# A change to a kernel

A Trainium2 kernel in raw Bass. Each change is traced through the code before it is run; then its result is given, and at the end why.

## The inputs

From the reference program:

~~~python
D_MODEL = 1024
BATCH = 1
SEQ = 256
DEPTH = 2
DEC_BATCH = 8
DEC_SEQ = 8
PAST_LEN = 1024
PAGE_SIZE = 128
N_A = DEPTH // 2
N_B = DEPTH - N_A
GLA_HEADS = 4
GLA_DK = D_MODEL // 2
GLA_DV = D_MODEL
GLA_DKH = GLA_DK // GLA_HEADS
GLA_DVH = GLA_DV // GLA_HEADS
GLA_GATE_RANK = 16
GLA_GATE_TAU = 16.0
GLA_CHUNK = 64
GLA_IN = 2 * GLA_DK + 2 * GLA_DV + GLA_GATE_RANK
FOX_HEADS = 8
FOX_HD = D_MODEL // FOX_HEADS
FOX_DIM = FOX_HEADS * FOX_HD
FOX_BLOCK_Q = 128
FOX_BF_MIN = 2.0
FOX_BF_MAX = 12.0
KV_OUT = 2 * FOX_DIM + FOX_HEADS
N_EXPERTS = 64
TOP_K = 8
N_GROUPS = 8
TOPK_GROUPS = 4
D_EXPERT = 256
D_SHARED = 256
ROUTED_SCALE = 2.5
EXPERT_BLOCK = 128
DEEPNORM_ALPHA = (2 * DEPTH) ** 0.25
DEEPNORM_BETA = (8 * DEPTH) ** -0.25
LN_EPS = 1e-5
RMS_EPS = 1e-6
kernel_name = 'yoco_gla_fox_moe_decoder_step'
~~~

The reference program's inputs, by name, type and shape:

~~~text
x_prompt: float32 [1, 256, 1024]
x_sample: float32 [8, 8, 1024]
c_prompt: float32 [1, 1024]
c_sample: float32 [8, 1024]
state_gla: float32 [1, 8, 4, 128, 256]
cache_k: float32 [80, 128, 8, 128]
cache_v: float32 [80, 128, 8, 128]
cache_logf: float32 [80, 128, 8]
page_table: int32 [8, 8]
gla_w_in: float32 [1, 1024, 3088]
gla_w_a2: float32 [1, 16, 512]
gla_b_a: float32 [1, 512]
gla_norm_g: float32 [1, 256]
gla_w_o: float32 [1, 1024, 1024]
kv_w_mod: float32 [1024, 2048]
kv_b_mod: float32 [2048]
kv_w: float32 [1024, 2056]
fox_b_f: float32 [8]
fox_w_q: float32 [1, 1024, 1024]
fox_w_o: float32 [1, 1024, 1024]
ada_w: float32 [2, 1024, 6144]
ada_b: float32 [2, 6144]
ln_g: float32 [2, 2, 1024]
ln_b: float32 [2, 2, 1024]
router_w: float32 [2, 1024, 64]
router_bias: float32 [2, 64]
exp_w_gate: float32 [2, 64, 1024, 256]
exp_w_up: float32 [2, 64, 1024, 256]
exp_w_down: float32 [2, 64, 256, 1024]
sh_w_gate: float32 [2, 1024, 256]
sh_w_up: float32 [2, 1024, 256]
sh_w_down: float32 [2, 256, 1024]
~~~

## The kernel

This version passes the check below. Parts that the changes do not touch are left out, as marked.

~~~python
from contextlib import ExitStack
import concourse.bass as bass
import numpy as np
from concourse import mybir
F32 = mybir.dt.float32
I32 = mybir.dt.int32
ALU = mybir.AluOpType
ACT = mybir.ActivationFunctionType
AX = mybir.AxisListType.X
ds = bass.ds
P = 128
D = 1024
KT = D // P
SEQ, DB, DT = 256, 8, 8
# ... lines 15 to 23 left out
FH, HD = 8, 128
PAGES, PAGE = 8, 128
PAST = PAGES * PAGE
CTX = PAST + DT
# ... lines 28 to 53 left out
    def __init__(self, sem, name, banks, jobs, fixed={}):
# ... lines 55 to 87 left out
        self.eng, self.sem, self.base, self.n = eng, sem, 0, 0
# ... lines 89 to 93 left out
    def run(self, ins):
        self.do(ins)
        self.settle()
class WeightRing:
    def __init__(self):
        self.pos, self.loads, self.owner, self.items = 0, [0] * UNITS, [None] * UNITS, {}
    def take(self, key, units, freed_by, loads=1):
# ... lines 101 to 110 left out
        self.items[key] = (u, self.loads[u], list(waits.values()))
# ... lines 112 to 118 left out
GROUPS = 2 * DB
# ... lines 120 to 152 left out
def hybrid_trunk_step(nc, W, O):
    ctx = ExitStack()
    sems = {}
    def sem(name):
        if name not in sems:
            sems[name] = ctx.enter_context(nc.semaphore(name))
        return sems[name]
    def sb(name, shape, dt=F32):
        return ctx.enter_context(nc.sbuf_tensor(name, shape, dt))
    def scratch(name, shape, dt=F32):
# ... lines 163 to 165 left out
    with ctx:
# ... lines 167 to 184 left out
        before = sb("before", [P, P])
# ... lines 186 to 207 left out
        pages = sb("pages", [1, DB * PAGES], I32)
# ... lines 209 to 214 left out
        stat = sb("stat", [P, 64])
        moment = sb("moment", [P, 3, 4])
        psum = [ctx.enter_context(nc.psum_tensor(f"bank{i}", [P, 512], F32)) for i in range(8)]
# ... lines 218 to 299 left out
        pT = carve(PAGES * P, PAGES, P)
# ... lines 301 to 319 left out
        own_bias = u[:, 2, :].rearrange("p (h n) -> p h n", n=P)
        key_bias = [m[:, :, :].rearrange("p a b -> p (a b)")[:, 0:PAST] for m in (mscale, mshift)]
        new_bias = mscale[:, 1, 0:2 * DB * DT].rearrange("p (g t) -> p g t", t=DT)
        sc = [ln_flat[:, 0:CTX], ring[:, 8, 0:CTX]]
# ... lines 324 to 330 stand in the diff
            return ring[:, unit:unit + 2, :].rearrange("p a (c n) -> p (a c) n", n=512)
        def key_page(j):
            return ring[:, 4 + j // 2, j % 2 * D:(j % 2 + 1) * D]
        def value_page(j):
            return ring[:, j // 2, j % 2 * D:(j % 2 + 1) * D]
        def state_of(t):
            return (upto64, after64, group64, 2) if t < ST else (upto8, after8, group8, 8)
        def sample_ada(b):
            return int(1 <= b <= ADA_IN_SAMPLE - 2)
        moe_pe = ["router_full", "selT_full", "order_full"] + ["sh_gu_full", "sh_turned", "sh_down_full"] * 3 + ["over_turned"]
# ... lines 341 to 354 stand in the diff
        events = {
            "pe_event": ["c_turned", "alr_full"] + ["z_full"] * 3
            + ["dec_full", "qdT_full", "kdT_full", "att_full", "upd_full", "o_full", "upd_full"] * 2
            + ["dec_full", "qdT_full", "kdT_full", "att_full"] + ["upd_full"] * (DB - 1) + ["o_full", "upd_full"]
            + moe_pe + ["lf_full", "f_full", "fT_full"] + fox_pe + moe_pe,
            "act_event": ["c_silu", "cT_ready", "alrT_ready"] + ["z_log_ready"] * 3
            + ["e_ready", "e_end_ready", "qdT_ready", "rms_ready"] * 3 + moe_act + ["lf_log_ready"] + fox_act + moe_act,
# ... lines 362 to 367 left out
            + ["kem_ready"] + sum([["kem_ready"] * (b < DB - 1) + ["sup_ready"] + ["ada_added"] * sample_ada(b)
                                   for b in range(DB)], []) + moe_dve + ["lf_neg_ready", "lf_ready", "f_ready", "fT_ready"] + fox_dve + moe_dve,
# ... lines 370 to 376 left out
        def wait(eng, event, n):
            eng.wait_ge(sem(owner_of[event]), counts[event][n - 1])
# ... lines 379 to 389 left out
        plan_jobs += [("fox_wo", j, t) for t in range(3) for j in range(2)]
        plan_jobs += [("comb", 1, t) for t in range(3)]
        lin = BankRing(sem, "lin", [0, 1, 5], plan_jobs,
                       {**{("w_in", j, t): 2 for j in range(GLA_FIRST, W_IN_N // 512) for t in range(3)},
                        **{("fox_wo", j, t): (2 * t + j) % 3 for j in range(2) for t in range(3)}})
# ... lines 395 to 410 left out
        s_full, v_used, fo_full = sem("s_full"), sem("v_used"), sem("fo_full")
# ... lines 412 to 511 left out
        def _(sp):
            def free_units(key):
                for s, n in wr.items[key][2]:
                    sp.wait_ge(s, n)
                return wr.items[key][0]
            def load_ada(n):
                unit = free_units(("ada", n))
                w = W["ada_w"][n] if n < 24 else W["kv_w_mod"][n - 24]
                b = W["ada_b"][n // 12] if n < 24 else W["kv_b_mod"]
                j = n % 12
                sp.dma_start(ring[:, unit:unit + 2, :].rearrange("p a n -> p (a n)"), w).then_inc(unit_full[unit], 16)
                if n >= 4:
                    adas.wait_drained(sp, n - 4)
                off = b.offset + j * 512
                sp.dma_start(ada_bias[:, n % 4, :],
                             dram(b, off, [[P, 4], [0, 32], [1, P]])).then_inc(sem(f"ada_bias{n % 4}"), 16)
            def load_linear(key, ap, j):
                unit = free_units(key)
                sp.dma_start(ring[:, unit:unit + 2, :].rearrange("p a n -> p (a n)"), ap[j]).then_inc(unit_full[unit], 16)
            def load_shared(l):
                stage = f"moe{l}"
                turn.wait_full(sp, (stage, 1, 1))
                for t in range(2):
                    sp.wait_ge(sem(f"u_stored{t}"), 16 * (l + 1))
                sp.wait_ge(sem("u_ready"), 3 * (stages.index(stage) + 1))
                for dst, w in ((sh_gate, W["sh_w_gate"]), (sh_up, W["sh_w_up"])):
                    sp.dma_start(dst, w[l].rearrange("(p c) n -> p c n", c=KT)).then_inc(sem("shared_loaded"), 16)
                sp.wait_ge(sem("ln_done"), 3 * (2 * l + 1))
                sp.dma_start(sh_down[:, :, :], W["sh_w_down"][l].rearrange("(f p) n -> p f n", f=2))\
                  .then_inc(sem("shared_loaded"), 16)
            def load_expert(l, e, s):
                sp.dma_start(ring[:, 3 * s:3 * s + 2, :].rearrange("p a n -> p (a n)"),
                             W["exp_w"][l, ds(e, 1)].rearrange("o p n -> p (o n)")[:, 0:2 * UNIT])\
                  .then_inc(unit_full[3 * s], 16)
            def load_down(l, e, s):
                sp.dma_start(ring[:, 3 * s + 2, :],
                             W["exp_w"][l, ds(e, 1)].rearrange("o p n -> p (o n)")[:, 2 * UNIT:3 * UNIT])\
                  .then_inc(unit_full[3 * s + 2], 16)
            def load_experts(l):
                for e in range(3):
                    free_units(("gate_up", l, e))
                    load_expert(l, e, e)
                    free_units(("down", l, e))
# ... lines 555 to 557 left out
                def steady(e, s):
                    sp.wait_ge(h_full, e + (base - 2))
                    load_expert(l, e, s)
                    sp.wait_ge(y_full, e + (base - 2))
                    load_down(l, e, s)
                with sp.Fori(1, NE // 3) as i:
# ... lines 564 to 589 stand in the diff
            for j in range(GLA_FIRST):
                load_linear(("w_in", j), W["gla_w_in"], j)
                for _ in range(ADA_AFTER[j]):
                    load_ada(n)
                    n += 1
            for j in range(GLA_FIRST, W_IN_N // 512):
                load_linear(("w_in", j), W["gla_w_in"], j)
            for n in range(n, ADA_N):
                if n >= ADA_N - 2:
                    load_linear(("gla_wo", n - ADA_N + 2), W["gla_w_o"], n - ADA_N + 2)
                load_ada(n)
            load_experts(0)
            for j in range(4):
                load_linear(("kv", j), W["kv_w"], j)
# ... lines 604 to 613 stand in the diff
            run = Steps(pool, sem("pool_step"))
            def triangle(out, compare, base, pattern, cm, fill=0.0):
                run.run(pool.affine_select(out=out, in_=out, pattern=pattern, compare_op=compare, fill=fill,
                                           base=base, channel_multiplier=cm))
# ... lines 618 to 635 left out
            pool.indirect_dma_start(
                out=mgate[0:DB * PAGES, 0, :], out_offset=None,
                in_=W["cache_logf"].rearrange("n r h -> n (r h)"),
# ... lines 639 to 651 left out
            for m, w in ((after64, 64), (upto64, 64), (after8, 8), (upto8, 8)):
                size = m.shape[1] // w
# ... lines 654 to 660 left out
            for m, w in ((group64, 64), (group8, 8)):
                size = m.shape[1]
# ... lines 663 to 706 left out
            def experts(l):
# ... lines 708 to 727 left out
                for e in range(60, 64):
                    one(e, e % 3, last=(e >= 61))
# ... lines 730 to 736 left out
            def gather_over(l, j):
                done = sem(f"pool_over{l}")
                col = pool.value_load(ov_idx[0:1, ds(j, 1)], min_val=0, max_val=1023)
                with pool.If(col < 512):
                    col = pool.value_load(ov_idx[0:1, ds(j, 1)], min_val=0, max_val=BLOCKS * NE - 1)
                    pool.tensor_copy(xi[:, 1:2], xidx[:, ds(col, 1)]).then_inc(done, 1)
                    pool.tensor_copy(yi[:, 1:2], yidx[:, ds(col, 1)]).then_inc(done, 1)
# ... lines 744 to 794 left out
            def fetch_bias(b, s):
                rows = bias_d.rearrange("(s i b) n -> s b i n", s=2, i=4)[s, ds(b, 1)].rearrange("o i n -> (o i) n")
                pool.dma_start(key_bias[s][0:P:GAP, :], rows.unsqueeze(1).to_broadcast([4, DT, PAST]))\
                    .then_inc(sem(f"bias_fetched{s}"), 16)
            def fetch_values(b, s):
                pool.dma_start(vn[0:DT, s, :], O["v_sample"][ds(b, 1)].rearrange("o t h d -> (o t) (h d)")
# ... lines 801 to 811 stand in the diff
            experts(1)
            overflow(1)
        SI = {s: n for n, s in enumerate(stages)}
        def u_ready(eng, stage, t):
            eng.wait_ge(sem("u_ready"), 3 * SI[stage] + t + 1)
        @block.scalar
        def _(act):
# ... lines 819 to 821 left out
            act.dma_start(ln[0:1, 0, :], W["c_prompt"]).then_inc(sem("c_loaded"), 16)
            act.dma_start(ln[1:9, 0, :], W["c_sample"]).then_inc(sem("c_loaded"), 16)
            act.dma_start(page_col[:, :], W["page_table"].rearrange("b (n o) -> (b n) o", o=1))\
# ... lines 825 to 840 left out
            def load_norm(l, sub):
                for i, w in enumerate((W["ln_g"], W["ln_b"])):
# ... lines 843 to 854 left out
            def std_tile(n, t):
                r = tile_rows(t)
                act.wait_ge(sem("var_ready"), 3 * n + t + 1)
                act.activation(moment[0:r, t, 2:3], moment[0:r, t, 1:2], ACT.Sqrt, bias=eps[0:r, 0:1])\
# ... lines 859 to 867 left out
            for t in range(2):
                act.dma_start(x[:, t, :], W["x_prompt"][0, t * P:(t + 1) * P, :]).then_inc(sem("x_loaded"), 16)
            act.dma_start(x[0:64, 2, :], W["x_sample"].rearrange("b t d -> (b t) d")).then_inc(sem("x_loaded"), 16)
            act.dma_start(w_small[:, :, 0:RANK], W["gla_w_in_rest"][0].rearrange("p (c n) -> p c n", c=KT)).then_inc(small, 16)
            act.dma_start(w_a2[:, :], W["gla_w_a2"][0]).then_inc(small, 16)
            turn.wait_full(act, ("lf",))
            act.copy(lf_pages[:, 0, :].rearrange("p (j h b) -> p h b j", j=PAGES, h=FH),
                     psum[turn.bank(("lf",))][:, :].rearrange("p (h b j) -> p h b j", h=FH, b=DB))\
               .then_inc(turn.is_free(("lf",)), 1)
            act.dma_start(b_a[:, :], row(W["gla_b_a"], GD)).then_inc(small, 16)
            act.dma_start(norm_g[:, :], row(W["gla_norm_g"], GV)).then_inc(small, 16)
            act.dma_start(b_f[:, :], row(W["fox_b_f"], FH)).then_inc(small, 16)
            act.dma_start(pages[:, :], W["page_table"].rearrange("(o b) n -> o (b n)", o=1)).then_inc(small, 16)
# ... lines 881 to 898 left out
            for j in range(GLA_FIRST):
# ... lines 900 to 911 left out
                if j == 0:
# ... lines 913 to 916 left out
                    act.dma_start(r_bias[:, :], row(W["router_bias"][0], NE)).then_inc(sem("router_loaded"), 16)
# ... lines 918 to 923 left out
            def load_state(b):
                act.dma_start(state[b].rearrange("p (h e) -> p h e", h=GH),
                              W["state_gla"][0, b].rearrange("h d e -> d h e")).then_inc(sem(f"state_loaded{b}"), 16)
            for t in range(3):
# ... lines 928 to 931 left out
                act.activation(kd[0:r, :], psum[0][0:r, :], ACT.Exp, scale=-1.0).then_inc(signal("e_ready"), 1)
                act.activation(e_end[0:r, :], psum[1][0:r, :], ACT.Exp)
                act.activation(egT[:, :, 0:groups], decay[:, 0:GH * groups].rearrange("p (h g) -> p h g", h=GH),
                               ACT.Exp).then_inc(signal("e_end_ready"), 1)
# ... lines 936 to 1067 left out
            def load_over_weights(l, j):
                col = act.value_load(ov_idx[0:1, ds(j, 1)], min_val=0, max_val=1023)
                with act.If(col < 512):
                    e = act.value_load(ov_e[0:1, ds(j, 1)], min_val=0, max_val=NE - 1)
                    act.dma_start(ring[:, 3:6, :].rearrange("p a n -> p (a n)"),
                                  W["exp_w"][l, ds(e, 1)].rearrange("o p n -> p (o n)")).then_inc(sem(f"over_w{l}"), 16)
# ... lines 1074 to 1099 left out
            act.dma_start(w_small[:, :, 0:FH], W["kv_w_rest"][0].rearrange("p (c n) -> p c n", c=KT))\
# ... lines 1101 to 1105 left out
            for (j, t), slot in KV_SLOTS:
# ... lines 1107 to 1111 left out
                if (j, t) == (3, 0):
                    wait(act, "lf_neg_ready", 1)
                    run.run(act.activation(lf_t[:, :, :], lf_t[:, :, :], ACT.Exp))
                    act.activation(lf_t[:, :, :], lf_t[:, :, :], ACT.Ln, bias=ones[:, 0:1])\
# ... lines 1116 to 1146 left out
            for h in range(FH):
                lin.wait_full(act, ("w_q", h))
                act.activation(qT[:, h, :], psum[lin.bank(("w_q", h))][:, 0:TOK], ACT.Copy, scale=HD ** -0.5)\
                   .then_inc(lin.is_free(("w_q", h)), 1)
            wait(act, "table_full", 4)
            load_mod(2, mgate, "gate_a", 1, sem("gate_loaded"))
            act.dma_start(w_small[:, :, :], W["router_w"][1].rearrange("(p c) n -> p c n", c=KT))\
               .then_inc(sem("router_loaded"), 16)
            act.dma_start(r_bias[:, :], row(W["router_bias"][1], NE)).then_inc(sem("router_loaded"), 16)
            for n in range(4):
                act.wait_ge(sem(f"kv_out{n}"), 32)
# ... lines 1158 to 1164 stand in the diff
                    act.wait_ge(fo_full, g - 1)
                for half in range(2):
                    wait(act, "pt_full", 5 * (g // 2) + 2 * (g % 2) + half + 1)
                    act.copy(probsT[g % 2][:, 4 * half:4 * half + 4, :].rearrange("p a b -> p (a b)"),
                             psum[5 - half][:, :]).then_inc(signal("pt_act"), 1)
            def prompt_exponents(g):
                nk = P * (g % 2 + 1)
                wait(act, "p_max_ready", g + 1)
                act.activation(p_sc[:, 0:nk], p_sc[:, 0:nk], ACT.Exp, bias=stat[:, 52:53],
                               accum_out=stat[:, 56:57]).then_inc(signal("p_exp_ready"), 1)
            def prompt_turned(g):
                n = g % 2 + 1
                wait(act, "p_turned", g + 1)
                act.copy(p_T[:, 0:n, :], psum[6][:, SEQ:SEQ + n * P].rearrange("p (a n) -> p a n", n=P))\
                   .then_inc(signal("p_T_ready"), 1)
            def prompt_out(g):
                h, qt = divmod(g, 2)
# ... lines 1182 to 1197 stand in the diff
            load_norm(1, 0)
            moe_front(1)
            experts(1)
            overflow(1)
# ... lines 1202 to 1213 left out
        def _(dve):
            run = Steps(dve, sem("dve_step"))
# ... lines 1216 to 1218 left out
            def add_ada(n):
# ... lines 1220 to 1223 left out
                elif n >= 4:
# ... lines 1225 to 1254 left out
            def moments_tile(n, t):
                r = tile_rows(t)
                xt, st = x[0:r, t, :], stat[0:r, 32:44]
# ... lines 1258 to 1262 left out
            def scaled_tile(n, t, out, m, ready):
                r = tile_rows(t)
                run.do(stt(out, x[0:r, t, :], moment[0:r, t, 0:1], m[0], ALU.subtract, ALU.mult))
                if ready is not None:
                    dve.wait_ge(sem("std_ready"), 3 * n + t + 1)
                    run.do(dve.reciprocal(moment[0:r, t, 3:4], moment[0:r, t, 2:3]))
# ... lines 1269 to 1496 left out
            def experts(l):
# ... lines 1498 to 1501 left out
                def rows_wanted(e, s):
                    dve.tensor_copy(xi[:, s:s + 1], xidx[:, ds(e, 1)]).then_inc(sem("xi_ready"), 1)
                def rows_returned(e, s):
                    dve.wait_ge(sem("y_ready"), e + (base + 1))
                    dve.tensor_copy(yi[:, s:s + 1], yidx[:, ds(e, 1)]).then_inc(sem("yi_ready"), 1)
# ... lines 1507 to 1512 left out
                def list_rest(b, n):
                    last = list_rows(run, ov_listed, ov_tab[:, b, :, :], range(n, n + 2))
# ... lines 1515 to 1658 left out
            for n in range(4):
                heads = slice(2 * n, 2 * n + 2)
                bias = psum[(2, 6, 3, 4)[n]][:, :].rearrange("p (h n) -> p h n", h=2)
                wait(dve, "table_full", n + 1)
                run.do(dve.tensor_copy(seen_bias[:, heads, 0:P], bias[:, :, 0:P]))
                run.do(tt(seen_bias[:, heads, P:SEQ], bias[:, :, P:SEQ], own_mask, ALU.add))
                run.do(tt(own_bias[:, heads, :], bias[:, :, 0:P], own_mask, ALU.add))
            run.settle()
            dve.nop().then_inc(signal("table_ready"), 1)
# ... lines 1668 to 1670 left out
            run.run(tt(new_bias, new_bias, causal8[:, :].unsqueeze(1).to_broadcast([P, GROUPS, DT]), ALU.add))
            def prompt_softmax(g):
                h, qt = divmod(g, 2)
                nk = P * (qt + 1)
                wait(dve, "ps_full", g + 1)
                if g:
                    wait(dve, "p_turned", g)
                bias = seen_bias[:, h, :] if qt else own_bias[:, h, :]
                run.run(stt(p_sc[:, 0:nk], psum[6][:, 0:nk], f_p[:, qt, h:h + 1], bias, ALU.add, ALU.add))
                dve.tensor_reduce(stat[:, 52:53], p_sc[:, 0:nk], AX, ALU.max, negate=True)\
                   .then_inc(signal("p_max_ready"), 1)
            def prompt_norm(g):
                wait(dve, "p_exp_ready", g + 1)
                run.run(dve.reciprocal(stat[:, 60:61], stat[:, 56:57]))
                ts(p_norm, ident[:, :], stat[:, 60:61], None, ALU.mult).then_inc(signal("p_norm_ready"), 1)
            def prepare(b):
                for s in range(2):
                    run.do(dve.tensor_copy(qz[:, s, :, 0:32:GAP], qT[:, 4 * s:4 * s + 4, SEQ + b * DT:SEQ + (b + 1) * DT]))
                    ins = dve.tensor_copy(kn[:, s, :, :], kTs[:, 4 * s:4 * s + 4, b * DT:(b + 1) * DT])
                    if s == 0:
                        run.do(ins)
                run.settle()
                ins.then_inc(signal("kn_ready"), 1)
            def new_probs_turned(b):
                if b:
                    dve.wait_ge(fo_full, 2 * b)
                wait(dve, "pt_full", 5 * b + 5)
                run.run(dve.tensor_copy(new_probsT[0][0:DT, :], psum[7][0:DT, P:2 * P]))
                dve.tensor_copy(new_probsT[1][0:DT, :], psum[7][0:DT, 3 * P:4 * P]).then_inc(signal("pt_dve"), 1)
# ... lines 1700 to 1706 stand in the diff
                    .then_inc(signal("og_ready"), 1)
            def out_turned(b):
                wait(dve, "ogT_full", b + 1)
                for s in range(2):
# ... lines 1711 to 1715 left out
                ins.then_inc(signal("og_done"), 1)
            def old_scores(g):
                b, s = divmod(g, 2)
                dve.wait_ge(sem(f"bias_fetched{s}"), 16 * (b + 1))
                dve.wait_ge(s_full, PAGES * b + 4)
                if b:
                    wait(dve, "pt_full", 5 * b)
                stt(sc[s][:, 0:512], psum[2 * s][:, :], fqc[:, g:g + 1], key_bias[s][:, 0:512], ALU.add, ALU.add)\
                    .then_inc(signal("sc_half"), 1)
                run.settle()
                wait(dve, "sc_half", g + 1)
                run.run(dve.tensor_reduce(stat[:, 24 + s:25 + s], sc[s][:, 0:512], AX, ALU.max, negate=True))
            def new_scores(g):
                b, s = divmod(g, 2)
                dve.wait_ge(s_full, PAGES * b + 8)
                run.run(stt(sc[s][:, 512:1024], psum[2 * s + 1][:, :], fqc[:, g:g + 1], key_bias[s][:, 512:1024],
                            ALU.add, ALU.add))
                stt(sc[s][:, PAST:], psum[7][:, s * DT:(s + 1) * DT], fqc[:, g:g + 1], new_bias[:, s * DB + b, :],
                    ALU.add, ALU.add).then_inc(sem("sc_ready"), 1)
                dve.wait_ge(sem("sc_ready"), g + 1)
                run.run(dve.tensor_reduce(stat[:, 26 + s:27 + s], sc[s][:, 512:CTX], AX, ALU.max, negate=True))
                tt(stat[:, 24 + s:25 + s], stat[:, 24 + s:25 + s], stat[:, 26 + s:27 + s], ALU.min)\
# ... lines 1738 to 1757 stand in the diff
            residual(2, "fox_wo", 4)
            moe_front(1)
            experts(1)
            overflow(1)
            combine(1)
        @block.tensor
        def _(pe):
            mm = pe.matmul
# ... lines 1766 to 1780 left out
            def product(job, t, unit):
                t0, r = TILES[t]
                lin.wait_free(pe, job)
                for c in range(KT):
                    for cols, out in lin_pieces(job, t):
                        ins = mm(out, uT[:, c, t0:t0 + r], ring_pair(unit)[:, c, cols],
                                 start=(c == 0), stop=(c == KT - 1), skip_group_check=(t == ST))
# ... lines 1788 to 1797 left out
            def ada(n):
                unit = weights_landed(pe, ("ada", n))
                adas.wait_free(pe, n)
                for c in range(KT):
                    for i in range(4):
                        ins = mm(psum[adas.bank(n)][32 * i:32 * i + 32, 0:P], cT[:, c, :],
                                 ring_pair(unit)[:, c, i * P:(i + 1) * P], start=(c == 0), stop=(c == KT - 1),
                                 tile_position=(0, 32 * i), skip_group_check=True)
# ... lines 1806 to 1812 left out
            def spread_rows(n):
# ... lines 1814 to 1816 left out
                for i in range(4):
                    cols = slice(i * P, (i + 1) * P)
                    mm(psum[6][:, cols], row_of[:, i, :], ada_out[:, n % 4, :], start=True, stop=True)
                    ins = mm(psum[7][0:DB * DT, cols], rows_of[:, i, :, :].rearrange("p b j -> p (b j)"),
                             ada_out[:, n % 4, :], start=True, stop=True)
                ins.then_inc(sem("row_full"), 1)
            def suffix(n):
                lin.wait_free(pe, ("suf", n))
                for page in range(PAGES - 1, 4 * n - 1, -1):
                    width = min(512, (page + 1) * P - n * 512)
                    first = (PAGES - 1 - page) * P + n * 512
                    ins = mm(psum[lin.bank(("suf", n))][0:64, 0:width], lf_pages[:, 0, page * 64:(page + 1) * 64],
                             later[:, first:first + width], start=(page == PAGES - 1), stop=(page == 4 * n),
                             skip_group_check=True)
# ... lines 1831 to 2026 left out
            def gate_up(s, gu, event):
                for kk in range(KT):
                    half, j = divmod(kk, 4)
                    for c in range(2):
                        ins = mm(psum[s][64 * c:64 * c + 64, 0:2 * P].rearrange("p (a n) -> p a n", a=2),
                                 xT[:, s, j * P + 64 * half:j * P + 64 * half + 64],
                                 gu[:, kk, :, c * P:(c + 1) * P], start=(kk == 0), stop=(kk == KT - 1),
                                 skip_group_check=True)
# ... lines 2035 to 2037 left out
            def down(s, w, event):
                for f in range(2):
                    for c in range(2):
                        ins = mm(psum[3 + s][64 * c:64 * c + 64, :], hT[:, s, 64 * f:64 * f + 64],
                                 w[:, f, c * 512:(c + 1) * 512], start=(f == 0), stop=(f == 1),
                                 skip_group_check=True)
# ... lines 2044 to 2155 left out
            mm(psum[2][:, 64:64 + FH], upto[:, :], lf[:, 0, :], start=True, stop=True)
            mm(psum[6][:, 64:64 + FH], ones[:, :], lf[:, 0, :], start=True, stop=False)
            mm(psum[6][:, 64:64 + FH], upto[:, :], lf[:, 1, :], start=False, stop=True)
            mm(psum[7][0:64, 64:64 + FH], upto8[:, :], lf[0:64, 2, :], start=True, stop=True).then_inc(signal("f_full"), 1)
# ... lines 2160 to 2163 left out
            for h in range(FH):
                if h == 2:
# ... lines 2166 to 2168 left out
                    for n in range(4):
                        for i in range(2):
                            ins = mm(psum[(2, 6, 3, 4)[n]][:, i * SEQ:(i + 1) * SEQ], selneg[:, 2 * n + i, :],
                                     fT[:, 0:SEQ], start=True, stop=True)
                        ins.then_inc(signal("table_full"), 1)
# ... lines 2174 to 2177 left out
                for c in range(KT):
                    ins = mm(psum[lin.bank(job)][:, 0:TOK], ring_pair(unit)[:, c, i * P:(i + 1) * P], uT[:, c, :],
# ... lines 2180 to 2183 left out
            wait(pe, "table_ready", 1)
            def prompt_scores(g):
                h, qt = divmod(g, 2)
                nk = P * (qt + 1)
                if g:
                    wait(pe, "o_prompt_done", g)
                mm(psum[6][:, 0:nk], qT[:, h, qt * P:(qt + 1) * P], kTp[:, h, 0:nk], start=True, stop=True)\
                    .then_inc(signal("ps_full"), 1)
            def prompt_turn(g):
                wait(pe, "p_norm_ready", g + 1)
                for a in range(g % 2 + 1):
                    ins = mm(psum[6][:, SEQ + a * P:SEQ + (a + 1) * P], p_sc[:, a * P:(a + 1) * P], p_norm,
                             start=True, stop=True)
                ins.then_inc(signal("p_turned"), 1)
            def prompt_values(g):
                h, qt = divmod(g, 2)
                wait(pe, "p_T_ready", g + 1)
                for a in range(qt + 1):
                    ins = mm(psum[6][:, 0:P], vp[:, a, h * HD:(h + 1) * HD], p_T[:, a, :],
                             start=(a == 0), stop=(a == qt))
                ins.then_inc(signal("po_full"), 1)
            def page_scores(b, j):
                pe.wait_ge(sem(f"k_landed{j}"), 16 * (b + 1))
                if j == 0:
                    wait(pe, "kn_ready", b + 1)
                if b and j == 0:
                    wait(pe, "sc_half", 2 * b)
                if b and j == 4:
                    pe.wait_ge(sem("sc_ready"), 2 * b)
                for s in range(2):
                    for i in range(4):
                        ins = mm(psum[2 * s + j // 4][32 * i:32 * i + 32, (j % 4) * P:(j % 4 + 1) * P], qz[:, s, i, :],
                                 key_page(j)[:, (4 * s + i) * P:(4 * s + i + 1) * P], start=True, stop=True,
# ... lines 2217 to 2224 stand in the diff
                           start=True, stop=True, tile_position=(0, 32 * i), skip_group_check=True)
            def turn_probs(g):
                wait(pe, "exp_ready", g + 1)
                if g >= 2 and g % 2 == 0:
                    wait(pe, "og_ready", g)
                for half in range(2):
                    if g:
                        wait(pe, "pt_act", 2 * (g - 1) + half + 1)
                    for a in range(4):
                        ins = pe.transpose(psum[5 - half][:, a * P:(a + 1) * P],
# ... lines 2235 to 2262 stand in the diff
                    for i in range(4):
                        ins = mm(group_sum[s][32 * i:32 * i + 32, :], new_probsT[s][0:DT, 32 * i:32 * i + 32],
                                 vn[0:DT, s, i * P:(i + 1) * P], start=False, stop=True,
                                 tile_position=(0, 32 * i), skip_group_check=True)
                    ins.then_inc(fo_full, 1)
            def turn_out(b):
                wait(pe, "og_ready", 2 * b + 2)
# ... lines 2270 to 2308 stand in the diff
            turn_out(DB - 1)
            product(("fox_wo", 1, 1), 1, units[1])
            wait(pe, "og_done", DB)
            for j in range(2):
                product(("fox_wo", j, 2), 2, units[j])
# ... lines 2314 to 2317 left out
def kernel(**inputs):
# ... lines 2319 to 2322 left out
    for name, a in laid_out(inputs).items():
        arrays[f"in_{name}"] = a
        w[name] = nc.dram_tensor(f"in_{name}", a.shape, mybir.dt.from_np(a.dtype), kind="ExternalInput").ap()
    for name, shape in OUTPUTS:
        o[name] = nc.dram_tensor(f"out_{name}", shape, F32, kind="ExternalOutput").ap()
# ... lines 2328 to 2330 left out
~~~

## The check

Each version is built for the chip and then run in the instruction-level simulator with its race detector on. The run must end, and the outputs must be finite and agree with the reference within bounds. A version can fail by a data race, a semaphore race, a deadlock, NaN or inf, wrong values, a read of memory that it has not written, or a refusal by the build. The simulator fills memory that was never written with NaN and refuses most reads of bytes that still belong to an earlier tile.

## Change 1, to the kernel above

~~~diff
--- before.py
+++ after.py
@@ -324,7 +324,10 @@
         kv_rows = kv_stage
         probsT = [pT, kv_stage[:, 0:2, :].rearrange("p s (a n) -> p (s a) n", n=P)]
         new_probsT = [pTn, kv_stage[:, 2, 0:P]]
-        group_sum = [psum[7][:, 256:256 + HD], psum[4][:, 0:HD]]
+        def prob_sum(g):
+            n = 18 + g % 2 + 4 * (g // 2 % 2)
+            return stat[:, n:n + 1]
+        group_sum = [psum[5][:, 0:HD], psum[4][:, 0:HD]]
         def tile_rows(t):
             return TILES[t][1]
         def ring_pair(unit):
@@ -341,14 +344,15 @@
         moe_act = ["sigmoid_ready", "selT_ready"] + ["sh_silu", "sh_hT_ready", "sh_out"] * 3
         moe_dve = ["chosen", "tab2_ready", "index_ready", "over_ready", "weighed"]
         moe_dve += ["sh_hidden"] * 3 + ["diag_ready", "over_listed", "over_placed"]
-        fox_pe, fox_act, fox_dve = ["table_full"] * 4, [], ["table_ready", "kn_ready"]
+        fox_pe, fox_act = ["table_full"] * 4, []
+        fox_dve = ["table_ready", "kn_ready"] + ["sc_half"] * 2 + ["max_ready"] * 2 + ["kn_ready"]
         for b in range(DB):
-            fox_pe += ["ps_full"] + ["ogT_full"] * (b >= 1) + ["p_turned", "po_full", "ps_full"] + ["pt_full"] * 5
-            fox_pe += ["p_turned", "po_full"]
-            fox_act += ["p_exp_ready", "p_T_ready", "o_prompt_done"] + ["exp_ready"] * 2 + ["pt_act"] * 2
-            fox_act += ["p_exp_ready"] + ["pt_act"] * 2 + ["p_T_ready", "o_prompt_done"]
-            fox_dve += ["p_max_ready"] + ["og_done"] * (b >= 1) + ["p_norm_ready"] + ["sc_half"] * 2 + ["max_ready"] * 2
-            fox_dve += ["p_max_ready"] + ["kn_ready"] * (b + 1 < DB) + ["p_norm_ready", "pt_dve"]
+            fox_pe += ["ogT_full"] * (b >= 1) + ["ps_full"] + ["pt_full"] * 5 + ["p_turned", "po_full"]
+            fox_pe += ["ps_full", "p_turned", "po_full"]
+            fox_act += ["exp_ready"] * 2 + ["pt_act"] * 2 + ["p_exp_ready"] + ["pt_act"] * 2 + ["p_T_ready", "o_prompt_done"]
+            fox_act += ["p_exp_ready", "p_T_ready", "o_prompt_done"]
+            fox_dve += ["og_done"] * (b >= 1) + ["p_max_ready", "p_norm_ready", "pt_dve"] + ["sc_half"] * (2 * (b + 1 < DB))
+            fox_dve += ["p_max_ready", "p_norm_ready"] + ["max_ready"] * (2 * (b + 1 < DB)) + ["kn_ready"] * (b + 2 < DB)
             fox_dve += ["og_ready"] * 2
         fox_pe += ["ogT_full"]
         fox_dve += ["og_done"]
@@ -564,26 +568,24 @@
                     for s in range(3):
                         steady(i * 3 + s, s)
                 steady(NE - 1, 0)
-            def load_pages(b, first=False, last=False):
-                page = [sp.value_load(pages[0:1, ds(b * PAGES + j, 1)], min_val=0,
-                                      max_val=W["cache_k"].shape[0] - 1) for j in range(PAGES)]
+            def page_at(b, j):
+                return sp.value_load(pages[0:1, ds(b * PAGES + j, 1)], min_val=0, max_val=W["cache_k"].shape[0] - 1)
+            def load_keys(j, page):
+                sp.dma_start(key_page(j), W["cache_k"][ds(page, 1)].rearrange("o p n -> (o p) n"))\
+                  .then_inc(sem(f"k_landed{j}"), 16)
+            def load_values(j, page):
+                sp.dma_start(value_page(j), W["cache_v"][ds(page, 1)].rearrange("o p n -> (o p) n"))\
+                  .then_inc(sem(f"v_landed{j}"), 16)
+            def load_pages(b, first=False):
                 for j in range(PAGES):
+                    keys, values = page_at(b + 1, j), page_at(b, j)
+                    sp.wait_ge(s_full, b * PAGES + (j + 1))
+                    load_keys(j, keys)
                     if not first:
-                        sp.wait_ge(s_full, b * PAGES + (j - PAGES + 1))
+                        sp.wait_ge(v_used, b * PAGES + (j - PAGES + 1))
                     elif j % 4 == 0:
-                        free_units(("fox_k", j // 4))
-                    sp.dma_start(key_page(j), W["cache_k"][ds(page[j], 1)].rearrange("o p n -> (o p) n"))\
-                      .then_inc(sem(f"k_landed{j}"), 16)
-                if last:
-                    for j in range(2):
-                        load_linear(("fox_wo", j), W["fox_w_o"], j)
-                for j in range(PAGES):
-                    if first and j % 4 == 0:
                         free_units(("fox_v", j // 4))
-                    elif not first:
-                        sp.wait_ge(v_used, b * PAGES + (j - PAGES + 1))
-                    sp.dma_start(value_page(j), W["cache_v"][ds(page[j], 1)].rearrange("o p n -> (o p) n"))\
-                      .then_inc(sem(f"v_landed{j}"), 16)
+                    load_values(j, values)
             for n in range(FIRST_ADA):
                 load_ada(n)
             n = FIRST_ADA
@@ -604,10 +606,18 @@
             for j in range(2):
                 load_linear(("w_q", j), W["fox_w_q"], j)
             sp.wait_ge(sem("small_loaded"), 16 * SMALL_LOADS)
+            for j in range(PAGES):
+                if j % 4 == 0:
+                    free_units(("fox_k", j // 4))
+                load_keys(j, page_at(0, j))
             load_pages(0, True)
             with sp.Fori(1, DB - 1) as b:
                 load_pages(b)
-            load_pages(DB - 1, last=True)
+            load_linear(("fox_wo", 0), W["fox_w_o"], 0)
+            for j in range(PAGES):
+                sp.wait_ge(v_used, PAGES * (DB - 2) + j + 1)
+                load_values(j, page_at(DB - 1, j))
+            load_linear(("fox_wo", 1), W["fox_w_o"], 1)
             load_experts(1)
         @block.gpsimd
         def _(pool):
@@ -801,11 +811,13 @@
                                [:, s * 512:(s + 1) * 512]).then_inc(sem(f"vn_fetched{s}"), 16)
             for s in range(2):
                 fetch_bias(0, s)
+            for s in range(2):
                 fetch_values(0, s)
             with pool.Fori(1, DB) as b:
                 for s in range(2):
                     pool.wait_ge(sem("sc_ready"), b * 2 + (s - 1))
                     fetch_bias(b, s)
+                for s in range(2):
                     pool.wait_ge(fo_full, b * 2 + (s - 1))
                     fetch_values(b, s)
             dispatch(1)
@@ -1158,7 +1170,7 @@
             def exponents(g):
                 s = g % 2
                 wait(act, "max_ready", g + 1)
-                act.activation(sc[s], sc[s], ACT.Exp, bias=stat[:, 24 + s:25 + s], accum_out=stat[:, 18 + s:19 + s])\
+                act.activation(sc[s], sc[s], ACT.Exp, bias=stat[:, 24 + s:25 + s], accum_out=prob_sum(g))\
                    .then_inc(signal("exp_ready"), 1)
             def probs_turned(g):
                 if g >= 2:
@@ -1182,16 +1194,16 @@
                 wait(act, "po_full", g + 1)
                 act.copy(uT[:, h, qt * P:(qt + 1) * P], psum[6][:, 0:P]).then_inc(signal("o_prompt_done"), 1)
             for b in range(DB):
-                prompt_exponents(2 * b)
-                prompt_turned(2 * b)
-                prompt_out(2 * b)
                 exponents(2 * b)
                 exponents(2 * b + 1)
                 if b == DB - 1:
                     load_modulation(4, 1, "m")
                 probs_turned(2 * b)
+                prompt_exponents(2 * b)
+                probs_turned(2 * b + 1)
+                prompt_turned(2 * b)
+                prompt_out(2 * b)
                 prompt_exponents(2 * b + 1)
-                probs_turned(2 * b + 1)
                 prompt_turned(2 * b + 1)
                 prompt_out(2 * b + 1)
             wait(act, "pt_full", 5 * DB)
@@ -1700,7 +1712,7 @@
             def group_out(g):
                 s = g % 2
                 dve.wait_ge(fo_full, g + 1)
-                run.run(dve.reciprocal(stat[:, 20 + s:21 + s], stat[:, 18 + s:19 + s]))
+                run.run(dve.reciprocal(stat[:, 20 + s:21 + s], prob_sum(g)))
                 if g >= 2:
                     wait(dve, "ogT_full", g // 2)
                 ts(og[:, s, :], group_sum[s], stat[:, 20 + s:21 + s], None, ALU.mult)\
@@ -1738,20 +1750,27 @@
                     .then_inc(signal("max_ready"), 1)
             lin.wait_drained(dve, ("w_q", FH - 1))
             prepare(0)
+            old_scores(0)
+            old_scores(1)
+            new_scores(0)
+            new_scores(1)
+            prepare(1)
             for b in range(DB):
-                prompt_softmax(2 * b)
                 if b:
                     out_turned(b - 1)
+                prompt_softmax(2 * b)
                 prompt_norm(2 * b)
-                old_scores(2 * b)
-                old_scores(2 * b + 1)
-                new_scores(2 * b)
-                new_scores(2 * b + 1)
+                new_probs_turned(b)
+                if b + 1 < DB:
+                    old_scores(2 * b + 2)
+                    old_scores(2 * b + 3)
                 prompt_softmax(2 * b + 1)
+                prompt_norm(2 * b + 1)
                 if b + 1 < DB:
-                    prepare(b + 1)
-                prompt_norm(2 * b + 1)
-                new_probs_turned(b)
+                    new_scores(2 * b + 2)
+                    new_scores(2 * b + 3)
+                if b + 2 < DB:
+                    prepare(b + 2)
                 group_out(2 * b)
                 group_out(2 * b + 1)
             out_turned(DB - 1)
@@ -2217,8 +2236,10 @@
                                  tile_position=(0, 32 * i), skip_group_check=True)
                 ins.then_inc(s_full, 1)
             def new_scores(b):
+                if b >= 2:
+                    wait(pe, "og_done", b - 1)
                 if b:
-                    wait(pe, "og_done", b)
+                    wait(pe, "pt_dve", b)
                 for s in range(2):
                     for i in range(4):
                         mm(psum[7][32 * i:32 * i + 32, s * DT:(s + 1) * DT], qz[:, s, i, :], kn[:, s, i, :],
@@ -2235,28 +2256,23 @@
                                            sc[g % 2][:, (4 * half + a) * P:(4 * half + a + 1) * P], ident[:, :])
                     ins.then_inc(signal("pt_full"), 1)
             def turn_new_probs(b):
+                if b:
+                    wait(pe, "og_done", b)
                 pe.wait_ge(sem("sc_ready"), 2 * b + 2)
                 for s in range(2):
                     ins = pe.transpose(psum[7][0:DT, (1 + 2 * s) * P:(2 + 2 * s) * P], sc[s][:, PAST:CTX], ident[:, :])
                 ins.then_inc(signal("pt_full"), 1)
-            def values(b, first, last):
-                for a in range(first, last):
-                    pe.wait_ge(sem(f"v_landed{a}"), 16 * (b + 1))
-                    for s in range(2):
-                        for i in range(4):
-                            ins = mm(group_sum[s][32 * i:32 * i + 32, :], probsT[s][:, a, 32 * i:32 * i + 32],
-                                     value_page(a)[:, (4 * s + i) * HD:(4 * s + i + 1) * HD], start=(a == 0), stop=False,
-                                     tile_position=(0, 32 * i), skip_group_check=True)
-                    ins.then_inc(v_used, 1)
-            def old_values(b):
-                wait(pe, "pt_act", 4 * b + 4)
-                wait(pe, "pt_dve", b + 1)
-                if b:
-                    wait(pe, "og_ready", 2 * b)
-                values(b, 0, PAGES // 2)
-                if b + 1 < DB:
-                    prompt_values(2 * b + 1)
-                values(b, PAGES // 2, PAGES)
+            def values(b, a):
+                if a == 0:
+                    wait(pe, "pt_act", 4 * b + 4)
+                    wait(pe, "pt_dve", b + 1)
+                pe.wait_ge(sem(f"v_landed{a}"), 16 * (b + 1))
+                for s in range(2):
+                    for i in range(4):
+                        ins = mm(group_sum[s][32 * i:32 * i + 32, :], probsT[s][:, a, 32 * i:32 * i + 32],
+                                 value_page(a)[:, (4 * s + i) * HD:(4 * s + i + 1) * HD], start=(a == 0), stop=False,
+                                 tile_position=(0, 32 * i), skip_group_check=True)
+                ins.then_inc(v_used, 1)
             def new_values(b):
                 for s in range(2):
                     pe.wait_ge(sem(f"vn_fetched{s}"), 16 * (b + 1))
@@ -2270,39 +2286,58 @@
                 for s in range(2):
                     ins = pe.transpose(psum[7][:, (1 + 2 * s) * P:(2 + 2 * s) * P], og[:, s, :], ident[:, :])
                 ins.then_inc(signal("ogT_full"), 1)
-            def keys_of(b):
-                page_scores(b, 0)
-                prompt_scores(2 * b)
-                page_scores(b, 1)
+            def turned_probs(b):
                 if b:
                     turn_out(b - 1)
-                page_scores(b, 2)
-                page_scores(b, 3)
-                prompt_turn(2 * b)
-                page_scores(b, 4)
-                new_scores(b)
-                page_scores(b, 5)
-                page_scores(b, 6)
-                prompt_values(2 * b)
-                page_scores(b, 7)
-                prompt_scores(2 * b + 1)
+                prompt_scores(2 * b)
                 turn_probs(2 * b)
                 turn_probs(2 * b + 1)
                 turn_new_probs(b)
+            for j in range(PAGES):
+                if j == PAGES - 1:
+                    new_scores(0)
+                page_scores(0, j)
+            for b in range(DB - 1):
+                turned_probs(b)
+                page_scores(b + 1, 0)
+                prompt_turn(2 * b)
+                page_scores(b + 1, 1)
+                values(b, 0)
+                values(b, 1)
+                prompt_values(2 * b)
+                for j in (2, 3):
+                    page_scores(b + 1, j)
+                    values(b, j)
+                prompt_scores(2 * b + 1)
+                page_scores(b + 1, 4)
+                new_scores(b + 1)
+                values(b, 4)
+                page_scores(b + 1, 5)
                 prompt_turn(2 * b + 1)
-            for b in range(DB - 1):
-                keys_of(b)
-                old_values(b)
+                values(b, 5)
+                page_scores(b + 1, 6)
+                values(b, 6)
+                page_scores(b + 1, 7)
+                prompt_values(2 * b + 1)
+                values(b, 7)
                 new_values(b)
-            keys_of(DB - 1)
+            b = DB - 1
+            turned_probs(b)
+            prompt_turn(2 * b)
+            for j in range(2):
+                values(b, j)
+            prompt_values(2 * b)
+            prompt_scores(2 * b + 1)
             units = [weights_landed(pe, ("fox_wo", 0))]
-            pe.wait_ge(sem("sc_ready"), GROUPS)
             product(("fox_wo", 0, 0), 0, units[0])
-            prompt_values(GROUPS - 1)
+            prompt_turn(2 * b + 1)
+            for j in range(2, PAGES):
+                values(b, j)
+            new_values(b)
+            prompt_values(2 * b + 1)
             units.append(weights_landed(pe, ("fox_wo", 1)))
             product(("fox_wo", 1, 0), 0, units[1])
-            old_values(DB - 1)
-            new_values(DB - 1)
+            wait(pe, "og_ready", GROUPS)
             wait(pe, "o_prompt_done", GROUPS)
             wait(pe, "pt_act", 2 * GROUPS)
             product(("fox_wo", 0, 1), 1, units[0])
~~~

### Trace

1. Inventory of the hunks.
- `group_sum[0]` moves from `psum[7][:, 256:...]` to `psum[5][:, 0:HD]`; `prob_sum(g)` names stat columns 18, 19, 22, 23.
- The event lists for PE, ACT and DVE in the fox stage are reordered.
- SP: `load_pages(b)` loads keys of b+1 and values of b; key prologue and value epilogue; `fox_wo` loads split around the last values.
- Pool: all bias fetches go before value fetches in a trip.
- ACT: `accum_out=prob_sum(g)`, new order of calls.
- DVE: scores run one sample ahead, `prepare` two ahead.
- PE: `new_scores`, `turn_new_probs` get new waits; `values(b, a)` loses `og_ready`; scores of b+1 interleave with values of b; new tail.

2. Do the event lists match the issue order, since `wait` uses `counts[event][n - 1]`?
- PE per sample: `turn_out(b-1)`, `prompt_scores`, two `turn_probs` (4 `pt_full`), `turn_new_probs` (1), `prompt_turn`, `prompt_values`, then scores, turn, values of 2b+1. The list reads `ogT_full`, `ps_full`, five `pt_full`, `p_turned`, `po_full`, `ps_full`, `p_turned`, `po_full`. The last sample keeps that order.
- ACT: two exponents, two `pt_act`, `p_exp_ready`, two `pt_act`, `p_T_ready`, `o_prompt_done`, then `p_exp_ready`, `p_T_ready`, `o_prompt_done` again. Equal.
- DVE: prologue `kn`, `sc_half`×2, `max`×2, `kn`; per trip `og_done`, `p_max`, `p_norm`, `pt_dve`, `sc_half`×2, `p_max`, `p_norm`, `max`×2, `kn`, `og_ready`×2. The guards b+1<DB and b+2<DB equal those in the code.

3. Bank 5 is now both a turn bank and an accumulator. Can the transposes overwrite sums? `turn_probs(g)` for even g≥2 keeps `wait(pe, "og_ready", g)`: g=2 needs og_ready 2, so `group_out(1)` has read bank 4 and `group_out(0)` bank 5. In the other direction `values(b, 0)` waits `pt_act` 4b+4, so ACT has copied all four halves of both banks. The dropped `og_ready` 2b wait in `old_values` is covered by that one in `turn_probs(2b)`, earlier on the same queue.
The Trainium skill says `first_mm` clears the whole bank on the written quadrants. Between `values(b, 0)` and `new_values(b)` PE writes banks 0–3, 6 and 7 only (in the tail, `product(("fox_wo", 0, 0))` takes ring index 0, bank 0). Each open group has its own bank, and the four tiles lie in different quadrants, so no partial sum loses its bits.

4. Tail use of bank 5. `fox_wo` index is (2t+j)%3: (0,0)→bank 0, (1,0)→bank 1, (0,1)→bank 5. Before (0,1) stands `wait(pe, "og_ready", GROUPS)`, so the last sums were read. Banks 0 and 1 were read by DVE: `turn_new_probs(7)` waited sc_ready 16, replacing the removed `pe.wait_ge(sem("sc_ready"), GROUPS)`.
Does (0,0) read finished `uT` columns? It needs prompt groups up to 14; `prompt_scores(15)` waits o_prompt_done 15 just before.

5. Bank 7, engine against engine. `new_scores(b+1)` on PE waits og_done b and pt_dve b+1: `out_turned(b-1)` and `new_probs_turned(b)` have read. `turn_new_probs(b)` waits og_done b and sc_ready 2b+2: turned output and new scores both read. `turn_out(b)` waits og_ready 2b+2, which DVE posts after its `new_scores(2b+3)`. `new_scores(0)` and `new_scores(1)`: the latter waits pt_dve 1; no turned output exists yet. Every change of owner has a wait.

6. Single buffers `qz`, `kn`. `prepare(1)` follows DVE `new_scores(1)`, which waited `s_full` 8; PE issues `new_scores(0)` before page 7, and the skill states that matmuls complete in program order. In the middle, `prepare(b+2)` follows the wait for s_full 8(b+2). `page_scores(b+1, 0)` waits kn_ready b+2, posted a trip earlier.

7. `sc` and stat. `old_scores(2b+2)` overwrites `sc[s]` and stat 24+s; its wait is pt_full 5(b+1), after all turns and so after both exponentials. Denominators: `exponents(2b+2)` may run before `group_out(2b)`, yet writes the other column pair (22, 23 against 18, 19). `exponents(2b+4)` reuses 18: its max_ready comes in DVE trip b+1, after `group_out(2b)` of trip b. Columns 22 and 23 overlap none of the printed fox columns (20, 21, 24–27, 52, 56, 60).

8. The first write of `sc` no longer follows `prompt_norm(0)` and its wait on ACT. Could `ln_flat` or ring unit 8 still be in use? `old_scores(0)` waits s_full 4, behind all w_q matmuls on PE, and DVE waited for w_q to drain. Earlier users of `ln_flat` on other engines are in lines left out. ACT's `kv_out` waits still precede every exponent, so `probsT[1]` stays covered; DVE's write to `kv_stage[:, 2, 0:P]` needs pt_full 5, hence exp_ready.

9. SP loads. First: keys 0 without `s_full`, then key (1, j) after s_full j+1 and value (0, j) after the free of `fox_v`. Trip b=3: key (4, j) after s_full 24+j+1, value (3, j) after v_used 16+j+1. Last loop trip b=6 loads keys 7 and values 6; the epilogue loads values 7 after v_used 48+j+1. Each is the last reader of that page. PE waits k_landed 16(b+2) and v_landed 16(b+1), and one load per semaphore is in flight since the page was consumed first.

10. Cycle? At PE trip b, keys b+1 need `s_full` ≤ 8b+8 and values b need `v_used` ≤ 8b, both posted in trip b-1, so SP never waits on the current trip. DVE trip b: `old_scores(2b+2)` needs pages 0–3 of b+1, all before `prompt_scores(2b+1)`, whose `ps_full` DVE wants next. Page 4 needs sc_ready 2b+2, from the trip before. `prompt_turn(2b)` needs `p_norm_ready`, from ACT's `prompt_exponents(2b)` after `probs_turned(2b)`, whose turns PE already issued. `prompt_turn(2b+1)` needs old scores (pages 0–3) and `ps_full`, both issued. `group_out` needs `new_values(b)`, which depends on neither.
Pool: bias b+1 waits behind `fetch_values(b)`, needing fo_full 2b from trip b-1. `fox_wo` 0 used to load before values 7, so its free cannot depend on them; its plan lines are left out.

11. Other rewrites. `key_bias[s]` is refetched after sc_ready 2b+s-1, the count of that group's last read. `vn` waits fo_full likewise. `og` waits ogT_full g//2; `p_sc` and `p_norm` wait on p_turned. `load_modulation(4, 1, "m")` at b=7 follows exp of group 15, hence max_ready 16: no key bias is still wanted.

12. Register count: SP now makes 48 `value_load` calls where 24 stood, but at most two are live together instead of eight. How registers are released is not printed; this is a residual build risk.

13. Weighing: no fault is met. The riskiest new access is the accumulation in bank 5, closed by `wait(pe, "og_ready", g)` and `wait(pe, "pt_act", 4 * b + 4)`; the remaining doubt is the unseen use of `ln_flat` and registers. The forecast is that the version passes.

Verdict before the run: it passes the check (chance of passing: 84 in 100).

### Result

The version passed the check. It also gave the right result on a Trainium2 chip.

## Why change 1 passed

A near version failed with a data race:

~~~text
RaceCondition: Single-core race (core 0)
READ(stat) without proper synchronization with prior op WRITE(stat) which is Activation instruction #377, but this READ is only synchronized with Activation instructions through #375.
Prior Instruction I-3272 : ACT Activation wait:S[dve_event]>=99 out=[dt.float32@ln_set:[[2048, 128], [1, 1032]], dt.float32@stat_set+18:[[64, 128], [1, 1]]] in=[dt.float32@ln_set:[[2048, 128], [1, 1032]], dt.float32@stat_set+24:[[64, 128], [1, 1]], 1, 0] func=ActivationFunctionType.Exp  update:S[act_event]++1
[cut]
~~~

From that version to this one:

~~~diff
--- before.py
+++ after.py
@@ -325,4 +325,7 @@
         probsT = [pT, kv_stage[:, 0:2, :].rearrange("p s (a n) -> p (s a) n", n=P)]
         new_probsT = [pTn, kv_stage[:, 2, 0:P]]
+        def prob_sum(g):
+            n = 18 + g % 2 + 4 * (g // 2 % 2)
+            return stat[:, n:n + 1]
         group_sum = [psum[5][:, 0:HD], psum[4][:, 0:HD]]
         def tile_rows(t):
@@ -1168,5 +1171,5 @@
                 s = g % 2
                 wait(act, "max_ready", g + 1)
-                act.activation(sc[s], sc[s], ACT.Exp, bias=stat[:, 24 + s:25 + s], accum_out=stat[:, 18 + s:19 + s])\
+                act.activation(sc[s], sc[s], ACT.Exp, bias=stat[:, 24 + s:25 + s], accum_out=prob_sum(g))\
                    .then_inc(signal("exp_ready"), 1)
             def probs_turned(g):
@@ -1710,5 +1713,5 @@
                 s = g % 2
                 dve.wait_ge(fo_full, g + 1)
-                run.run(dve.reciprocal(stat[:, 20 + s:21 + s], stat[:, 18 + s:19 + s]))
+                run.run(dve.reciprocal(stat[:, 20 + s:21 + s], prob_sum(g)))
                 if g >= 2:
                     wait(dve, "ogT_full", g // 2)
~~~

The easiest break is in the softmax denominators. DVE now issues `new_scores(2 * b + 2)` in trip b before `group_out(2 * b)`, so `max_ready` lets ACT run `exponents(2 * b + 2)` while the reciprocal for group 2b has not yet read its sum. The line that keeps this right is `n = 18 + g % 2 + 4 * (g // 2 % 2)`: samples alternate between columns 18, 19 and 22, 23. Column 18 is next written by `exponents(2b + 4)`. The `max_ready` it needs is posted in DVE trip b + 1, after `group_out(2b)` in trip b.

The near version kept `accum_out=stat[:, 18 + s:19 + s]` in a single pair and differs only in these lines. Its message names the earlier write I-3272, an Exp with an output at `stat_set+18`, and a READ(stat) synchronized only through #375, not #377. The reader is not named; it is likely the reciprocal in `group_out` on that column, met by the next sample's exponential. In the kernel before the change, `group_out` of one sample stood before the next sample's scores on DVE, which protected the single pair.

The rule, that a read must be ordered with the write it meets, comes from the message. What the race would give on a chip was not run.

The trace in hindsight. The forecast was right. Step 7 decided it: it saw that `exponents(2b+2)` may run before `group_out(2b)` and closed that with the other column pair, the very fault of the near version. Step 13 put bank 5 first as the riskiest access, where the near version failed on the sums. One clause of step 10 is false: on PE `new_values(b)` stands behind `prompt_turn(2 * b + 1)`, so through queue order it does depend on the old scores and on `ps_full`; no cycle follows, because neither of those needs `group_out(2 * b)`. Step 8 (earlier uses of `ln_flat`), the `fox_wo` plan in step 10 and the registers in step 12 rested on left-out lines or unprinted behaviour; the pass settles the build and simulator doubts there, and the chip run gave the right result.

To carry over. When work for the next sample is moved ahead of the last reader of the present one, check each small statistic written on the way, such as an accumulator output column, and count how many copies are live at once.
